# A change to a kernel

A Trainium2 kernel in raw Bass. Each change is traced through the code before it is run; then its result is given, and at the end why.

## The inputs

From the reference program:

~~~python
D_MODEL = 1024
BATCH = 1
SEQ = 128
DEPTH = 2
DEC_BATCH = 1
DEC_SEQ = 1024
PAST_LEN = 128
GRID_W = 64
HEAD_DIM = 64
ATT_HEADS = 8
ATT_KV_HEADS = 2
ATT_GROUP = ATT_HEADS // ATT_KV_HEADS
ATT_WIDTH = ATT_HEADS * HEAD_DIM
KV_WIDTH = ATT_KV_HEADS * HEAD_DIM
M_HEADS = 4
M_DIM = 64
M_WIDTH = M_HEADS * M_DIM
G_GROUPS = 4
G_WIDTH = D_MODEL - ATT_WIDTH - M_WIDTH
CHUNK = 128
Q_BLOCK = 128
D_FF = 4 * D_MODEL
ROPE_BASE = 10000.0
EPS = 1e-6
DEEPNORM_ALPHA = (2 * DEPTH) ** 0.25
DEEPNORM_BETA = (8 * DEPTH) ** -0.25
PROJ_SIZES = (ATT_WIDTH, KV_WIDTH, KV_WIDTH, M_WIDTH, M_WIDTH, M_WIDTH, M_WIDTH, 4 * M_HEADS, G_WIDTH, G_WIDTH)
PROJ_WIDTH = ATT_WIDTH + 2 * KV_WIDTH + 4 * M_WIDTH + 4 * M_HEADS + 2 * G_WIDTH
kernel_name = "hybrid_diffusion_prefix_step"
_drawn_inputs = setup_inputs
def setup_inputs(seed: int = 0) -> dict:
    key = jax.random.key(seed)
    ks = jax.random.split(key, 32)
    nrm = lambda k, shape, s: jax.random.normal(k, shape, jnp.float32) * s
    D = D_MODEL
    gate_off = jnp.array([0.0, 3.0, 0.0, 3.0], jnp.float32)[None, :, None]
    return {
        "x_prompt": nrm(ks[0], (BATCH, SEQ, D), 1.0),
        "x_sample": nrm(ks[1], (DEC_BATCH, DEC_SEQ, D), 1.0),
        "c": nrm(ks[2], (DEC_BATCH, D), 1.0),
        "cache_attn_k": nrm(ks[3], (DEC_BATCH, DEPTH, PAST_LEN, ATT_KV_HEADS, HEAD_DIM), 1.0),
        "cache_attn_v": nrm(ks[4], (DEC_BATCH, DEPTH, PAST_LEN, ATT_KV_HEADS, HEAD_DIM), 1.0),
        "state_mlstm_C": nrm(ks[5], (DEC_BATCH, DEPTH, 2, M_HEADS, M_DIM, M_DIM), 0.1),
        "state_mlstm_n": nrm(ks[6], (DEC_BATCH, DEPTH, 2, M_HEADS, M_DIM), 0.1),
        "state_mlstm_m": nrm(ks[7], (DEC_BATCH, DEPTH, 2, M_HEADS), 0.5),
        "c_ctx": nrm(ks[8], (D,), 1.0),
        "w_mod": nrm(ks[9], (DEPTH, D, 6 * D), 0.5 * D ** -0.5),
        "b_mod": nrm(ks[10], (DEPTH, 6 * D), 0.1),
        "w_in": nrm(ks[11], (DEPTH, D, PROJ_WIDTH), D ** -0.5),
        "q_norm_g": 1.0 + nrm(ks[12], (DEPTH, HEAD_DIM), 0.1),
        "k_norm_g": 1.0 + nrm(ks[13], (DEPTH, HEAD_DIM), 0.1),
        "mlstm_gate_b": gate_off + nrm(ks[14], (DEPTH, 4, M_HEADS), 0.3),
        "gmlp_ln_g": 1.0 + nrm(ks[15], (DEPTH, G_WIDTH), 0.1),
        "gmlp_ln_b": nrm(ks[16], (DEPTH, G_WIDTH), 0.02),
        "gmlp_ws": nrm(ks[17], (DEPTH, G_GROUPS, CHUNK, CHUNK), CHUNK ** -0.5),
        "gmlp_bs": 1.0 + nrm(ks[18], (DEPTH, G_GROUPS, CHUNK), 0.1),
        "w_out": nrm(ks[19], (DEPTH, D, D), DEEPNORM_BETA * D ** -0.5),
        "ln1_g": 1.0 + nrm(ks[20], (DEPTH, D), 0.1),
        "ln1_b": nrm(ks[21], (DEPTH, D), 0.02),
        "w_ff1": nrm(ks[22], (DEPTH, D, D_FF), D ** -0.5),
        "w_ff2": nrm(ks[23], (DEPTH, D_FF, D), DEEPNORM_BETA * D_FF ** -0.5),
        "ln2_g": 1.0 + nrm(ks[24], (DEPTH, D), 0.1),
        "ln2_b": nrm(ks[25], (DEPTH, D), 0.02),
    }
def setup_inputs(seed=0):
    import zlib
    import numpy as np
    out = dict(_drawn_inputs(seed))
    spreads = {}
    factors = {'cache_attn_k': 8.0,
     'cache_attn_v': 8.0,
     'state_mlstm_C': 8.0,
     'state_mlstm_n': 8.0,
     'state_mlstm_m': 8.0,
     'q_norm_g': 8.0,
     'gmlp_ln_g': 3.964,
     'gmlp_ln_b': 8.0,
     'gmlp_bs': 4.636}
    for name, (base, spread) in spreads.items():
        noise = np.random.default_rng([zlib.crc32(name.encode()), seed]).standard_normal(out[name].shape)
        drawn = base * np.exp(spread * noise) if base else spread * noise
        out[name] = jnp.asarray(drawn.astype(out[name].dtype))
    for name, factor in factors.items():
        out[name] = (out[name] * factor).astype(out[name].dtype)
    return out
~~~

## The kernel

This version passes the check below. Parts that the changes do not touch are left out, as marked.

~~~python
from contextlib import ExitStack
import numpy as np
import concourse.bass as bass
from concourse import mybir
ALU = mybir.AluOpType
ACT = mybir.ActivationFunctionType
AX = mybir.AxisListType
F32 = mybir.dt.float32
F32R = mybir.dt.float32r
P = 128
D = 1024
KT = D // P
SEQ = 128
DEC_SEQ = 1024
NS = DEC_SEQ // P
NT = NS + 1
TOK = NT * P
GRP = 3 * P
# ... lines 19 to 33 left out
ZQ, ZK, ZV = 0, 0, 128
# ... lines 35 to 37 left out
RAW = 4
ROWS = 36
VE = HD + 1
PV = 2 * VE
# ... lines 42 to 48 left out
START = 8
NSLOT = 11
NCH = 4
CHUNKS = NL * 3 * NCH
# ... lines 53 to 55 left out
def ring_order():
    def group(n):
        return [("w", n * SLOTS + j) for j in range(SLOTS)]
    out, m = [], NCH
    def chunks(n):
# ... lines 61 to 63 left out
        return [("m", c * KT + k) for c in range(m - n, m) for k in range(KT)]
# ... lines 65 to 73 left out
AT = {e: i for i, e in enumerate(RING)}
C_ID, C_MF, C_MB, C_BM, C_SEL, C_SELP = 0, 128, 256, 384, 514, 514 + 8 * 128
NCONST = C_SELP + 4 * 128
def hidden_blocks():
    out = []
    for m in range(HC // P):
        for ks in (range(KT // 2), range(KT // 2, KT)) if m in (0, 3) else (range(KT),):
            out += [(m, g, ks) for g in range(3)]
    return out
def first_blocks():
    lower, upper = range(KT // 2), range(KT // 2, KT)
    out = [(0, 0, lower), (0, 1, lower), (0, 0, upper), (0, 1, upper), (0, 2, range(KT))]
# ... lines 86 to 117 left out
def build(nc, x_in, cond, w_mod, m_slots, b_mod, w_slots, consts, rope, cache_k, cache_v, state0, row_in,
          qk_g, gln, ws_t, bs_t, ln_gb, y_out, k_out, v_out, c_out, n_out, m_out):
    x1_dram = nc.dram_tensor("x1_dram", (NT, P, D), F32, kind="Internal").ap()
    zq_dram = nc.dram_tensor("zq_dram", (NT, P, W), F32, kind="Internal").ap()
    zk_dram = nc.dram_tensor("zk_dram", (NT, P, W), F32, kind="Internal").ap()
    gate_dram = nc.dram_tensor("gate_dram", (NL, 2, 2, D), F32, kind="Internal").ap()
    with ExitStack() as ctx:
# ... lines 125 to 128 left out
        a_m = a_a + 2 * KT * TOK * 4
# ... lines 130 to 144 left out
        hf = put("hf", [3, D])
        modw = put("modw", [2, KT, W])
# ... lines 147 to 154 left out
        hf2 = put("hf2", [2, D])
# ... lines 156 to 174 left out
        hi = put("hi", [KT, TOK], F32R)
        lo = put("lo", [KT, TOK], F32R)
# ... lines 177 to 236 left out
        sc = put("sc", [KT, 2])
        sce = put("sce", [KT, 2])
        condt = put("condt", [KT, 2])
# ... lines 240 to 264 left out
        modb0 = put("modb0", [NCH, P])
# ... lines 266 to 268 left out
        ps = ctx.enter_context(nc.psum_tensor("ps", [P, 8, 512], F32))
        def sem(name):
            return ctx.enter_context(nc.semaphore(name))
        names = """passed const_ld mk_done mod_b_ld mod_b0_ld mod_st mod_ready silu_e mod_ps mod_row mod_tp mod_col phase_end
            w_hi_done w_lo_done w_used
            xT_ps hf_done hi_done h_done row_ld
# ... lines 275 to 283 left out
        S = dict((n, sem(n)) for n in names)
# ... lines 285 to 289 left out
        X_BANKS = ((3, 4), (5, 7))
# ... lines 291 to 328 left out
        def ff_chunks(l, i):
            if l:
                return []
            return [m for m in range(3 * NCH + FF_CHUNKS * i, 3 * NCH + FF_CHUNKS * (i + 1)) if m < CHUNKS]
        def stored(l):
            return 16 * 4 * NCH * (l + 1)
        def kind_of(m):
            return m // NCH % 3
        def split_hi(act, L, g, prev, js=range(SLOTS)):
# ... lines 338 to 344 left out
        def split_lo(dve, L, g, js=range(SLOTS)):
            for j in js:
                dve.wait_ge(S["w_hi_done"], slot(L, g, j) + 1)
                dve.tensor_tensor(w_lo[:, j, :], w_raw[:, j % RAW, :], w_hi[:, j, :].bitcast(F32),
                                  ALU.subtract).then_inc(S["w_lo_done"], 1)
        def col(L, which, kind, kt, g):
            c = which * 32 + (kind * 2 + kt // 4) * 8 + g * 4 + kt % 4
            return modc[:, c:c + 1]
# ... lines 353 to 356 left out
        def _(sp):
# ... lines 358 to 362 left out
            for n in range(2):
                sp.wait_ge(S["mod_ps"], KT * (n + 1))
                sp.dma_start(modw[:, n], w_mod[2 + n]).then_inc(mod_w_ld[n], 16)
            for j in range(3):
                sp.dma_start(acc[:, 3 * j:3 * j + 3], x_in[3 * j:3 * j + 3].rearrange("t p d -> p t d")).then_inc(x_ld[j], 16)
            for i, (kind, n) in enumerate(RING):
                if i >= RAW:
                    before, k = RING[i - RAW]
                    sp.wait_ge(S["w_lo_done" if before == "w" else "mod_ps"], k + 1)
                src = w_slots[n] if kind == "w" else m_slots[n - NCH * KT]
                sp.dma_start(w_raw[:, i % RAW, :], src).then_inc(w_ld[i % RAW], 16)
        @block.gpsimd
        def _(pool):
            pool.memset(half[:], -0.5)
            pool.sem_inc(S["h_done"], START)
            pool.sem_inc(S["sum_done"], START)
            pool.dma_start(modb0[:], b_mod[0:NCH].rearrange("c p f -> p c f")).then_inc(S["mod_b0_ld"], 16)
            pool.wait_ge(S["mk_done"], 1)
            pool.memset(ones[:], 1.0)
            def bias_of(m):
                if m > NCH:
                    pool.wait_ge(S["mod_row"], m)
                pool.dma_start(modb[:], b_mod[m]).then_inc(S["mod_b_ld"], 16)
            def gates_out(m):
                l, c = m // (3 * NCH), m % NCH
                pool.wait_ge(S["mod_row"], m + 1)
                own(pool)
                for j in range(4):
                    o = (j % 2) * W + c * P
                    pool.dma_start(gate_dram[l, j // 2, :, o:o + P], modr[32 * j:32 * j + 2, :]).then_inc(S["mod_st"], 16)
            def rstd(L, k, ap, n):
                pool.wait_ge(S["pow_in"], 3 * L + k + 1)
                return pool.tensor_tensor(ap, ap, half[:, 0:NT * n].rearrange("p (a b) -> p a b", b=n), ALU.pow)
            def deviation(n, t):
                r = rs[:, t:t + 1]
                pool.wait_ge(S["ln_sq"], n + 1)
# ... lines 399 to 412 stand in the diff
                pool.memset(qbd[:], 0.0).then_inc(S["ml_zero"], 1)
                pool.memset(vext[:], 1.0).then_inc(S["ml_zero"], 1)
                for m in range(NCH, 3 * NCH) if L == 0 else ():
                    bias_of(m)
                    if kind_of(m) == 2:
                        gates_out(m)
                pool.wait_ge(S["row_free"], L + 1)
                own(pool)
                pool.dma_start(cs[:, 0], state0[L]).then_inc(S["cs_ld"], 16)
                pool.memset(cs[:, 9], 0.0).then_inc(S["ml_zero"], 1)
                def spill(s_):
                    pool.wait_ge(S["z_done"], START + 45 * L + 27 + s_ + 1)
                    own(pool)
                    dst = zq_dram if s_ < NT else zk_dram
                    pool.dma_start(dst[s_ % NT], stg[:, s_ % 2]).then_inc(S["sp_out1" if s_ % 2 else "sp_out0"], 16)
                for s_ in range(2 * NT):
                    spill(s_)
                pool.wait_ge(S["z_ps"], START + 45 * (L + 1))
                own(pool)
                pool.dma_start(wst[:], ws_t[L]).then_inc(S["gm_ld"], 16)
                pool.dma_start(bst[:], bs_t[L]).then_inc(S["gm_ld"], 16)
                pool.dma_start(glnb[:], gln[L]).then_inc(S["gm_ld"], 16)
                pool.wait_ge(S["sp_out0"], 16 * NT * (L + 1))
                pool.wait_ge(S["sp_out1"], 16 * NT * (L + 1))
                pool.dma_start(vn[:], zk_dram[:, :, 2 * P:W].rearrange("t p d -> p t d")).then_inc(S["gm_ld"], 16)
                pool.dma_start(kvz[:], zk_dram[:, :, 0:2 * P].rearrange("t p d -> p t d")).then_inc(S["zk_ld"], 16)
                pool.wait_ge(S["cs_ready"], L + 1)
                own(pool)
                for d in range(2):
                    for h in range(MH):
                        part = slice((h % 2) * HD, (h % 2) * HD + HD)
                        pool.dma_start(c_out[L, d, h], cs[part, 10, d, h // 2, 0:HD]).then_inc(S["st_out"], 16)
                        pool.dma_start(n_out[L, d, h], cs[part, 10, d, h // 2, HD:VE]).then_inc(S["st_out"], 16)
                    pool.dma_start(m_out[L, d], mrow[32 * d:32 * d + MH, 3, NS:NT]).then_inc(S["st_out"], 16)
# ... lines 447 to 482 left out
                def step(t, g, nk, pk, nn, prep):
                    G, E, B, A = counts(L, t, g)
                    def added(k):
                        pool.wait_ge(S["ex_done"], START + E + k + 1)
                        pool.wait_ge(S["sum_done"], START + A + k - 1) if k > 1 else pool.wait_ge(S["pv_done"], START + B - PASSES)
                        pool.tensor_tensor(psm[:, g], psm[:, g] if k > 1 else pr[:, 0], pr[:, k], ALU.add).then_inc(S["sum_done"], 1)
# ... lines 489 to 513 left out
                pool.wait_ge(S["xT_ps"], 2 * NT * (L + 1))
                own(pool)
                pool.memset(acc[:], 0.0).then_inc(S["acc_zero"], 1)
                for m in range(3 * NCH, CHUNKS) if L == 0 else ():
# ... lines 518 to 544 left out
        def _(act):
# ... lines 546 to 548 left out
            act.activation(sce[:], condt[:], ACT.Exp, scale=-1.0).then_inc(S["silu_e"], 1)
            act.copy(idr[:], ident[:])
            act.copy(mkr[:], maskt[:]).then_inc(S["mk_done"], 1)
            def hi_of(t, src, count):
                act.wait_ge(S["hf_done"], START + count + 1)
                act.copy(hi[:, :, bass.ds(t * P, P)], src.rearrange("p (k c) -> p k c", c=P)).then_inc(S["hi_done"], 1)
            def squares(n, t, x, out):
                act.wait_ge(S["ln_mu"], n + 1)
                act.drain()
                act.activation(out, x, ACT.Square, bias=nmean[:, t:t + 1], accum_out=rs[:, t:t + 1]).then_inc(S["ln_sq"], 1)
            def modulated(L, t):
                n, u = 2 * NT * L + NT + t, t % 2
                act.wait_ge(S["xT_ps"], n + 1)
                act.wait_ge(S["h_done"], START + n - 1)
                for kt in range(KT // 2, KT):
                    act.activation(hf2[:, u, kt * P:(kt + 1) * P], ps[:, X_BANKS[u][1], (kt % 4) * P:(kt % 4 + 1) * P], ACT.Identity,
                                   bias=col(L, 1, 0, kt, int(t < NS)), scale=col(L, 1, 1, kt, int(t < NS)))
                act.drain()
                hi_of(t, hf2[:, u], n)
            def z_tile(L, c, t, dst, src):
                act.wait_ge(S["z_ps"], START + 45 * L + 9 * c + t + 1)
                act.copy(dst, src).then_inc(S["z_done"], 1)
            def values_m(L, n, done):
                act.copy(vexts[n % 2][:, :, 0:HD], z[:, n, ZVM:ZVM + 256].rearrange("p (h e) -> p h e", e=HD)).then_inc(S[done], 1)
            def states_v(L, n):
                act.wait_ge(S["z_done"], START + 45 * L + 18 + n + 1)
                act.wait_ge(S["u_ps"], START + NT * L + n - 1)
                if n == 0:
                    act.wait_ge(S["ml_zero"], 3 * L + 2)
                if n == 1:
                    act.wait_ge(S["row_free"], L + 1)
                    act.copy(vext2[:, :, HD:VE], ones[:, 0:MH].unsqueeze(2))
                values_m(L, n, "u_v")
            def weights(L, n, d):
                N = NT * L + n
                if d == 0:
                    act.wait_ge(S["u_ps"], START + NT * (L + 1))
                    act.wait_ge(S["m_num"], START + N - 1)
                    values_m(L, n, "m_st")
                else:
                    act.wait_ge(S["m_fin"], START + N - 1)
                    act.activation(ogs[n % 2][:], z[:, n, ZOM:ZOM + 256], ACT.Exp, scale=-1.0).then_inc(S["m_og"], 1)
                act.wait_ge(S["m_D"], START + 2 * N + d + 1)
                for h in range(MH):
                    ins = act.activation(wts[n % 2][:, d, h], ps[:, 3, h * P:(h + 1) * P], ACT.Exp,
                                         bias=cols[:, n, 0, d, h:h + 1])
# ... lines 595 to 601 stand in the diff
                act.wait_ge(S["row_ld"], 16 * L + 16)
                for g in range(3):
                    act.wait_ge(S["g_ps"], 3 * L + g + 1)
                    act.activation(ri[:, g * GRP:(g + 1) * GRP], ps[0:ROWS, 4 + g, 0:GRP], ACT.Identity, bias=rcon[:, 0:1])
                    ins = act.activation(rf[:, g * GRP:(g + 1) * GRP], ps[64:64 + ROWS, 4 + g, 0:GRP], ACT.Identity, bias=rcon[:, 1:2])
                ins.then_inc(S["gr_done"], 1)
                def turn(c):
                    split_hi(act, L, c + 1, (S["z_ps"], START + 45 * L + 9 * c + 9))
                for t in range(NT):
                    if t == NT - 1:
                        turn(0)
                    z_tile(L, 0, t, z[:, t, ZUG:ZUG + 256], ps[:, t % 2, 0:256])
                act.wait_ge(S["abs_row"], L + 1)
                act.activation(r_b[:], r_b[:], ACT.Exp, scale=-1.0)
                act.drain()
                act.activation(r_b[:], r_b[:], ACT.Ln, bias=1.0).then_inc(S["act_row"], 1)
                for t in range(NT):
                    if t == NT - 1:
                        turn(1)
                    z_tile(L, 1, t, z[:, t, 0:W], ps[:, (1 + t) % 2, :])
                    if t == 4:
                        act.wait_ge(S["dve_row"], L + 1)
                        act.activation(rf[:], rf[:], ACT.Exp)
                        act.activation(r_r[:], r_r[:], ACT.Exp)
                    if t == 5:
                        act.activation(r_d[:], r_d[:], ACT.Exp, scale=-1.0)
                        act.activation(mrow[:, 4], mrow[:, 4], ACT.Exp).then_inc(S["act_row"], 1)
                for t in range(NT):
                    if t == NT - 1:
                        turn(2)
                    z_tile(L, 2, t, z[:, t, W:2 * W], ps[:, t % 2, :])
                    states_v(L, t)
                for s_ in range(2 * NT):
# ... lines 635 to 644 left out
                for t in range(NT):
                    act.activation(vn[:, t], vn[:, t], ACT.Identity, bias=nbias[:, t:t + 1],
                                   scale=rs[:, t:t + 1]).then_inc(S["gm_x"], 1)
# ... lines 648 to 650 left out
                for v in range(HKV):
# ... lines 652 to 654 left out
                    ins = act.copy(vst[:, v, 9, 0:HD], kvz[:, NS, ZV + c:ZV + c + HD])
                ins.then_inc(S["v_st"], 1)
                with act.Fori(0, 5) as i:
                    for u in range(2):
                        n = 10 * L + 2 * i + u
                        k2 = bass.ds((2 * i + u) * P, P)
# ... lines 661 to 701 left out
                for t in range(NT):
                    act.wait_ge(S["yT_ps"], NT * L + t + 1)
                    for k in range(2):
                        ins = act.copy(hi[:, 4 * k:4 * k + 4, t * P:(t + 1) * P],
                                       ps[:, X_BANKS[t % 2][k], :].rearrange("p (a b) -> p a b", b=P))
                    ins.then_inc(S["y_hi"], 1)
# ... lines 708 to 744 left out
        def _(dve):
            dve.memset(modr[:], 0.0)
            for n in ("hf_done", "u_done", "m_qk", "m_sw", "m_fin", "gm_vn", "k_lo",
# ... lines 748 to 750 left out
            dve.tensor_scalar(sce[:], sce[:], 1.0, None, ALU.add)
            dve.drain()
            dve.reciprocal(sce[:], sce[:])
            dve.drain()
            dve.tensor_tensor(sc[:], sce[:], condt[:], ALU.mult).then_inc(S["mod_ready"], 1)
            def mod_rows(m, bank):
                dve.wait_ge(S["mod_ps"], KT * (m + 1))
                if m < NCH:
                    dve.wait_ge(S["mod_b0_ld"], 16)
                else:
                    dve.wait_ge(S["mod_b_ld"], 16 * (m - NCH + 1))
                if m:
                    before = [n for n in range(m) if kind_of(n) < 2]
                    dve.wait_ge(S["mod_tp"], len(before))
                    if kind_of(m - 1) == 2:
                        dve.wait_ge(S["mod_st"], 64 * (m - len(before)))
                own(dve)
                b = modb0[:, m] if m < NCH else modb
                for j in range(4):
                    r = slice(32 * j, 32 * j + 2)
                    ins = dve.tensor_tensor(modr[r, :], ps[r, bank, m % NCH * P:(m % NCH + 1) * P], b[r, :], ALU.add)
                ins.then_inc(S["mod_row"], 1)
            def mod_columns(m, bank):
                k, c = kind_of(m), m % NCH
                dve.wait_ge(S["mod_tp"], len([n for n in range(m + 1) if kind_of(n) < 2]))
                for j in range(4):
                    o = 32 * k + 8 * j + c
                    src = ps[:, bank, 32 * j:32 * j + 2]
                    if j < 2:
                        ins = dve.tensor_copy(modc[:, o:o + 5:4], src)
                    else:
                        ins = dve.tensor_scalar(modc[:, o:o + 5:4], src, 1.0, None, ALU.add)
                ins.then_inc(S["mod_col"], 1)
# ... lines 784 to 797 stand in the diff
                dve.drain()
                dve.tensor_scalar(nmean[:, t:t + 1], a, b, -1.0 / D, ALU.add, ALU.mult).then_inc(S["ln_mu"], 1)
            def normal(n, t, x, weights, done):
                dve.wait_ge(S["ln_sq"], n + 1)
                dve.scalar_tensor_tensor(x, x, nmean[:, t:t + 1], w_row(weights, 0), ALU.add, ALU.mult)
                dve.drain()
                dve.wait_ge(S["ln_rstd"], n + 1)
                dve.scalar_tensor_tensor(x, x, rs[:, t:t + 1], w_row(weights, 1), ALU.mult, ALU.add).then_inc(done, 1)
            def modulate2(L, t):
                n, u = 2 * NT * L + NT + t, t % 2
                dve.wait_ge(S["xT_ps"], n + 1)
                dve.wait_ge(S["h_done"], START + n - 1)
                for kt in range(KT // 2):
                    ins = dve.tensor_scalar(hf2[:, u, kt * P:(kt + 1) * P], ps[:, X_BANKS[u][0], kt * P:(kt + 1) * P],
                                            col(L, 1, 1, kt, int(t < NS)), col(L, 1, 0, kt, int(t < NS)), ALU.mult, ALU.add)
                ins.then_inc(S["hf_done"], 1)
# ... lines 814 to 822 stand in the diff
                        mod_rows(NCH + i, 3)
                        if kind_of(NCH + i) < 2:
                            mod_columns(NCH + i, 2)
                for part in range(3):
                    modulation(0, part)
                split_lo(dve, L, 1)
                dve.wait_ge(S["gr_done"], L + 1)
                dve.scalar_tensor_tensor(r_b[:], rf[:], -1.0, rf[:], ALU.mult, ALU.max).then_inc(S["abs_row"], 1)
                dve.memset(r_r[:], 1.0)
                dve.memset(r_d[:], 0.0)
                dve.memset(r_m[:], 0.0)
                dve.memset(mrow[:], 0.0)
                dve.drain()
                dve.memset(r_r[:, 0:TOK:P], 0.0)
                dve.wait_ge(S["act_row"], 2 * L + 1)
                dve.scalar_tensor_tensor(rf[:], rf[:], 0.0, r_b[:], ALU.min, ALU.subtract)
                dve.drain()
                F, Bk = slice(0, MH), slice(32, 32 + MH)
                dve.tensor_tensor_scan(r_b[F], r_r[F], rf[F], 0.0, ALU.mult, ALU.add)
                dve.tensor_tensor_scan(r_b[Bk, ::-1], r_r[Bk], rf[Bk, ::-1], 0.0, ALU.mult, ALU.add)
                dve.drain()
                dve.tensor_copy(r_d[F, P:DEC_SEQ:P], r_b[F, P - 1:DEC_SEQ - P:P])
                dve.tensor_copy(r_d[Bk, P - 1:DEC_SEQ - P:P], r_b[Bk, P:DEC_SEQ:P])
                dve.tensor_tensor(ri[:], ri[:], r_b[:], ALU.subtract)
                dve.drain()
                N = DEC_SEQ
                dve.tensor_tensor_scan(r_m[F, 0:N], r_d[F, 0:N], ri[F, 0:N], rcon[F, 2:3], ALU.add, ALU.max)
                dve.tensor_tensor_scan(r_m[F, N:TOK], r_d[F, N:TOK], ri[F, N:TOK], 0.0, ALU.add, ALU.max)
                dve.tensor_tensor_scan(r_m[Bk, N - 1::-1], r_d[Bk, N - 1::-1], ri[Bk, N - 1::-1], rcon[Bk, 2:3], ALU.add, ALU.max)
                dve.tensor_tensor_scan(r_m[Bk, TOK - 1:N - 1:-1], r_d[Bk, TOK - 1:N - 1:-1], ri[Bk, TOK - 1:N - 1:-1],
                                       0.0, ALU.add, ALU.max)
                dve.drain()
                dve.tensor_copy(mrow[F, 0], r_b[F, P - 1:TOK:P])
                dve.tensor_copy(mrow[Bk, 0], r_b[Bk, 0:TOK:P])
# ... lines 857 to 861 left out
                dve.tensor_tensor(mrow[:, 3], mrow[:, 0], mrow[:, 1], ALU.add)
# ... lines 863 to 866 left out
                dve.tensor_tensor(mrow[:, 4], mrow[:, 2], mrow[:, 1], ALU.subtract)
                v3 = lambda r: r[:].rearrange("p (c t) -> p c t", t=P)
                dve.tensor_tensor(v3(rf), v3(ri), b2(mrow[:, 1], P), ALU.subtract)
                dve.tensor_tensor(v3(r_r), b2(mrow[:, 2], P), v3(r_m), ALU.subtract)
                dve.tensor_tensor(r_d[:], r_b[:], r_m[:], ALU.add).then_inc(S["dve_row"], 1)
# ... lines 872 to 875 left out
                for a in range(3):
                    src = ps[:, 4 + a, 0:12 * ROWS].rearrange("p (b q r) -> p b q r", b=3, r=ROWS)
                    for d in range(2):
                        dve.tensor_copy(cols[:, 3 * a:3 * a + 3, :, d], src[:, :, :, 32 * d:32 * d + MH])
                for p_ in range(2):
                    dve.tensor_copy(dec[:, :, 0, p_], ps[:, 7, p_ * NT:p_ * NT + NS])
                    ins = dve.tensor_copy(dec[:, :, 1, p_], ps[:, 7, (2 + p_) * NT:(2 + p_) * NT + NS][:, ::-1])
                ins.then_inc(S["row_free"], 1)
                dve.drain()
                split_lo(dve, L, 2)
                def keys_w(n):
# ... lines 887 to 889 left out
                    for d in range(2):
                        ins = dve.scalar_tensor_tensor(kws[n % 2][:, d].rearrange("p (h e) -> p h e", e=HD),
                                                       z[:, n, ZKM:ZKM + 256].rearrange("p (h e) -> p h e", e=HD), M_SCALE,
                                                       b2(cols[:, n, 1, d], HD), ALU.mult, ALU.mult)
                    ins.then_inc(S["u_kw"], 1)
                def states(n, s_f, s_b):
                    dve.wait_ge(S["u_ps"], START + NT * L + n + 1)
                    for d, s_ in enumerate((s_f, s_b)):
                        for e in range(2):
                            a = slice(HD * e, HD * e + HD)
                            src = ps[a, 4 + 2 * (n % 2) + d, 0:2 * PV].rearrange("p (a b) -> p a b", b=PV)
                            ins = dve.tensor_copy(cs[a, s_, d], src[:, :, e * VE:(e + 1) * VE])
                    ins.then_inc(S["u_done"], 1)
# ... lines 903 to 918 left out
                for i in range(NS):
                    dve.tensor_tensor(tmp, flat(cs[:, i]), b2(dec[:, i].rearrange("p a b -> p (a b)"), VE), ALU.mult)
                    dve.drain()
                    ins = dve.tensor_tensor(flat(cs[:, i + 1]), flat(cs[:, i + 1]), tmp, ALU.add)
                    dve.drain()
                ins.then_inc(S["cs_ready"], 1)
                def turned(n):
# ... lines 926 to 928 left out
                    for e in range(2):
                        a = slice(HD * e, HD * e + HD)
# ... lines 931 to 933 left out
                def weighted(n):
# ... lines 935 to 938 left out
                    for d in range(2):
                        ins = dve.tensor_tensor(wt_[:, d].rearrange("p a b -> p (a b)"), ps[:, 2, :],
                                                wt_[:, d].rearrange("p a b -> p (a b)"), ALU.mult)
                    ins.then_inc(S["m_sw"], 1)
                    dve.wait_ge(S["m_og"], N + 1)
                    dve.tensor_scalar(og_[:], og_[:], 1.0, None, ALU.add)
                    dve.drain()
                    dve.reciprocal(og_[:], og_[:])
                def outputs_m(n):
# ... lines 948 to 953 left out
                    for d in range(2):
                        dve.tensor_tensor(hn[:, d], hn[:, d], v(4 + d), ALU.add)
# ... lines 956 to 965 left out
                    dve.tensor_tensor(hh[:, 0], hh[:, 0], hh[:, 1], ALU.add)
# ... lines 967 to 987 left out
                dve.tensor_scalar(rs[:], mv[:, :, 1], EPS, None, ALU.add).then_inc(S["pow_in"], 1)
                def normed_v(i):
# ... lines 990 to 993 left out
                    dve.tensor_tensor(v3, v3, spread(glnb[:, 1], 3), ALU.add).then_inc(S["gm_vn"], 1)
                def gated(i):
                    ug = z[:, 3 * i:3 * i + 3, ZUG:ZUG + 256]
                    dve.wait_ge(S["gm_ps"], 3 * L + i + 1)
                    for u in range(3):
                        dve.tensor_tensor(gs[:, u].rearrange("p (a b) -> p a b", b=HD),
                                          ps[:, 3 * (i % 2) + u, 0:256].rearrange("p (a b) -> p a b", b=HD),
                                          b2(bst[:], HD), ALU.add)
# ... lines 1002 to 1018 left out
                dve.tensor_reduce(ss[:, :, HQ:HQ + HKV], sk.rearrange("p (a b c) -> p a b c", b=HKV, c=HD), AX.X, ALU.add)
                dve.drain()
                k3 = ss[:, :, HQ:HQ + HKV]
                dve.tensor_scalar(k3, k3, 1.0 / HD, EPS, ALU.mult, ALU.add).then_inc(S["pow_in"], 1)
                for i in range(3):
# ... lines 1024 to 1026 left out
                    dve.tensor_reduce(ss[:, 3 * i:3 * i + 3, 0:HQ], sq[:].rearrange("p a (b c) -> p a b c", c=HD), AX.X, ALU.add)
                    dve.drain()
                q3 = ss[:, :, 0:HQ]
                dve.tensor_scalar(q3, q3, 1.0 / HD, EPS, ALU.mult, ALU.add).then_inc(S["pow_in"], 1)
# ... lines 1031 to 1033 left out
                def normed(t, nh, c0, k0, which, extra):
# ... lines 1035 to 1038 left out
                    dve.scalar_tensor_tensor(o_, o_, extra, spread(gq[:, which], nh), ALU.mult, ALU.mult)
                    dve.drain()
                def rotated(t, nh, a):
# ... lines 1042 to 1050 left out
                    dve.tensor_tensor(qd[:, a:a + nh, 0], qd[:, a:a + nh, 0], qd[:, a:a + nh, 1], ALU.add)
# ... lines 1052 to 1060 left out
                for v in range(HKV):
                    kv_ = kn4[:, 0:NS, v]
                    dve.tensor_tensor(kd[:, 0:NS, v, 0], kv_, rp[:, :, 0], ALU.mult)
                    for r in range(2):
                        h_ = slice(r * HD // 2, (r + 1) * HD // 2)
# ... lines 1066 to 1069 left out
                for v in range(HKV):
                    dve.tensor_tensor(kd[:, 0:NS, v, 0], kd[:, 0:NS, v, 0], kd[:, 0:NS, v, 1], ALU.add)
                for tile, src in ((NS, kvt[:, 0]), (NT, kn[:, NS])):
                    dve.tensor_copy(kd[:, tile], src.rearrange("p (a b) -> p a b", b=HD).unsqueeze(2)
                                    .broadcast_to([P, HKV, 2, HD]))
                dve.drain()
                for v in range(HKV):
                    ins = dve.tensor_copy(kd[:, 0:NS, v, 1], kd[:, 0:NS, v, 0])
                ins.then_inc(S["kd_done"], 1)
                with dve.Fori(0, 5) as i:
                    for u in range(2):
                        n = 2 * i + u
                        dve.wait_ge(S["k_hi"], 10 * L + n + 1)
                        dve.tensor_copy(kst2[0:HD, :, bass.ds(n * P, P)], kst[0:HD, :, bass.ds(n * P, P)])
                        dve.tensor_tensor(kst[HD:P, :, bass.ds(n * P, P)], ps[HD:P, u, 0:2 * P].rearrange("p (a b) -> p a b", b=P),
                                          q_hi[HD:P, u, 0:2].bitcast(F32), ALU.subtract).then_inc(S["k_lo"], 1)
# ... lines 1086 to 1095 left out
                def queries_lo(G, g):
                    dve.wait_ge(S["q_hi_done"], G + 1)
                    dve.tensor_tensor(q_lo[0:HD, g], ps[0:HD, 7, :].rearrange("p (a b) -> p a b", b=P),
                                      q_hi[0:HD, g].bitcast(F32), ALU.subtract).then_inc(S["q_lo_done"], 1)
# ... lines 1100 to 1103 left out
                def outputs(t, g, G, nk):
# ... lines 1105 to 1108 left out
                    if nk > 1:
                        dve.tensor_reduce(rinv[:], s4, AX.X, ALU.add)
# ... lines 1111 to 1114 left out
                        dve.tensor_tensor(o3, o3, o4[:, :, 0:HD], ALU.add)
# ... lines 1116 to 1134 left out
                for g in range(2):
                    queries(0, g)
                queries_lo(NG * L, 0)
                for h in range(HG):
                    maximum(NG * L, 0, h, NT)
                walk(dve, L, step)
                outputs(NS, 1, NG * (L + 1) - 1, 1)
                phase(dve, L, 4)
                def y_low(t):
                    dve.wait_ge(S["y_hi"], NT * L + t + 1)
                    for k in range(2):
                        r = (slice(None), slice(4 * k, 4 * k + 4), slice(t * P, (t + 1) * P))
                        ins = dve.tensor_tensor(lo[r], ps[:, X_BANKS[t % 2][k], :].rearrange("p (a b) -> p a b", b=P),
                                                hi[r].bitcast(F32), ALU.subtract)
                    ins.then_inc(S["y_lo"], 1)
                def residual(n, t):
                    k = 18 * L + 9 * n + t
                    g = int(t < NS)
                    dve.wait_ge(S["o_out"], START + k + 1)
                    dve.tensor_tensor(lnt[:, (n + t) % 2], ps[:, t % 3, :], gate[:, g, n * W:(n + 1) * W], ALU.mult)
                    dve.drain()
                    r = x_half(t, n)
                    dve.scalar_tensor_tensor(r, r, ALPHA, lnt[:, (n + t) % 2], ALU.mult, ALU.add,
                                             accum_out=mv[:, t, n:n + 1]).then_inc(S["xr_half"], 1)
                y_low(0)
                y_low(1)
                for t in range(NT):
                    if t + 2 < NT:
                        y_low(t + 2)
                    if t == 0:
                        dve.wait_ge(S["xa_ld"], 16 * 5 * (L + 1))
                    if t == NT - 1:
                        split_lo(dve, L, 6)
# ... lines 1168 to 1177 stand in the diff
                    residual(1, t)
                    negated_mean(t, mv[:, t, 0:1], mv[:, t, 1:2])
                    if t == NT - 1:
                        split_lo(dve, L, 7, range(RAW))
                    if t:
                        normal1(t - 1)
                    if t >= 5:
                        low2(t - 5)
                    if t >= 4:
                        modulate2(L, t - 4)
                low2(4)
                modulate2(L, 5)
                normal1(NT - 1)
                low2(5)
                modulate2(L, 6)
                split_lo(dve, L, 7, range(RAW, SLOTS))
                for t in range(7, NT):
                    modulate2(L, t)
                    low2(t - 1)
                low2(NT - 1)
                def hidden(i, b):
                    n = 12 * (NFF * L + i) + b
                    dve.wait_ge(S["r_done"], START + n + 1)
                    dve.tensor_tensor(fsq[:, b % 2], fr[:, b % 2], fr[:, b % 2], ALU.mult)
                    dve.drain()
                    r = (slice(None), slice((b % 3) * GRP, (b % 3 + 1) * GRP))
                    dve.wait_ge(S["fhi_done"], n + 1)
                    dve.tensor_tensor(f_lo[b // 3][r], fsq[:, b % 2], f_hi[b // 3][r].bitcast(F32), ALU.subtract).then_inc(S["flo_done"], 1)
                def summed(i, s_, by_halves):
                    n = 18 * (NFF * L + i) + s_
                    t, h_ = output_blocks(by_halves)[s_]
                    dve.wait_ge(S["f_ps"], START + n + 1)
                    a = acc[:, t, h_ * W:(h_ + 1) * W]
                    dve.tensor_tensor(a, a, ps[:, 3 + s_ % 3, :], ALU.add).then_inc(S["f_acc"], 1)
# ... lines 1212 to 1240 left out
                for t in range(NT + 1):
                    if t < NT:
# ... lines 1243 to 1251 left out
                        dve.scalar_tensor_tensor(a, x1t[:, t], ALPHA, a, ALU.mult, ALU.add, accum_out=mv[:, t, 0:1])
# ... lines 1253 to 1259 left out
        def _(pe):
# ... lines 1261 to 1266 left out
            def mod_slots(m, ks, bank):
                c = m % NCH
                if m and ks[0] == 0:
                    pe.wait_ge(S["mod_row"], m)
                for k in ks:
                    if m < NCH:
                        src = modw[:, m % 2, k]
                        pe.wait_ge(mod_w_ld[m % 2], 16 * (m // 2 + 1))
                    else:
                        n = m * KT + k
                        src = w_raw[:, AT["m", n] % RAW]
                        pe.wait_ge(w_ld[AT["m", n] % RAW], landed("m", n))
                    for j in range(4):
                        mm = pe.matmul(ps[32 * j:32 * j + 2, bank, c * P:(c + 1) * P], sc[:, k, :], src[:, j * P:(j + 1) * P],
                                       start=(k == 0), stop=(k == KT - 1))
                    mm.then_inc(S["mod_ps"], 1)
            def mod_turn(m, bank):
                pe.wait_ge(S["mod_row"], m + 1)
                before = len([n for n in range(m) if kind_of(n) < 2])
                if before:
                    pe.wait_ge(S["mod_col"], before)
                pe.transpose(ps[:, bank, 0:98], modr[0:98, :], ident[0:98, 0:98]).then_inc(S["mod_tp"], 1)
            for m in range(NCH):
                mod_slots(m, range(KT), 6)
                mod_turn(m, 7)
            def product(out, a_hi, a_lo, b_hi, b_lo, first, last, used=None):
                mm = pe.matmul(out, a_hi, b_hi, start=first, stop=False)
                if used is not None:
                    mm.then_inc(used, 1)
                pe.matmul(out, a_hi, b_lo, start=False, stop=False)
                return pe.matmul(out, a_lo, b_hi, start=False, stop=last)
            def dense(L, g, t, bank, cols_, wait_w, last_tile, done):
                out = ps[:, bank, 0:cols_]
                a = slice(t * P, (t + 1) * P)
                for k in range(KT):
                    if wait_w:
                        pe.wait_ge(S["w_lo_done"], slot(L, g, k) + 1)
                    mm = product(out, hi[:, k, a], lo[:, k, a], w_hi[:, k, 0:cols_], w_lo[:, k, 0:cols_],
                                 k == 0, k == KT - 1, S["w_used"] if last_tile and k else None)
                mm.then_inc(done, 1)
            for L in range(NL):
# ... lines 1308 to 1314 stand in the diff
                phase(pe, L, 0)
                for g in range(3):
                    a = slice(g * GRP, (g + 1) * GRP)
                    for k in range(KT):
                        if g == 0:
                            pe.wait_ge(S["w_lo_done"], slot(L, 0, k) + 1)
                        mm = product(ps[:, 4 + g, 0:GRP], w_hi[:, k, 256:384], w_lo[:, k, 256:384], hi[:, k, a], lo[:, k, a],
                                     k == 0, k == KT - 1)
                    mm.then_inc(S["g_ps"], 1)
                def modulation(c, t):
                    here = Z_CHUNKS.get(c, ()) if L == 0 else ()
                    if not here or t == 0:
                        return
                    n, w_ = (2, 4) if len(here) == 3 else (3, 3)
                    i, at = (t - 1) // n, (t - 1) % n * w_
                    if i < len(here):
                        mod_slots(NCH + here[i], range(at, min(at + w_, KT)), 3)
                    if 0 < i <= len(here) and at == 0 and kind_of(NCH + here[i - 1]) < 2:
                        mod_turn(NCH + here[i - 1], 2)
                def rows_T():
                    pe.wait_ge(S["act_row"], 2 * L + 2)
                    own(pe)
                    for t in range(NT):
                        for q, r in enumerate((ri, rf, r_r, r_d)):
                            o = (t % 3) * 4 * ROWS + q * ROWS
                            pe.transpose(ps[:, 4 + t // 3, o:o + ROWS], r[:, t * P:(t + 1) * P], ident[0:ROWS, 0:ROWS])
                    pe.wait_ge(S["ml_ld"], 32 * L + 32)
                    for j in range(4):
                        mm = pe.matmul(ps[:, 7, j * NT:(j + 1) * NT], selp[0:ROWS, j], mrow[:, 4], start=True, stop=True)
                    mm.then_inc(S["rt_ps"], 1)
                def states(n):
                    pe.wait_ge(S["u_v"], NT * L + n + 1)
                    pe.wait_ge(S["u_kw"], NT * L + n + 1)
                    pe.wait_ge(S["u_done"], START + NT * L + n - 1)
# ... lines 1349 to 1439 left out
                def scores_T(G, E, g, j, nk, pk):
# ... lines 1441 to 1444 left out
                    k2 = slice((j if nk == NT else NT) * P, (j + 1 if nk == NT else NT + 1) * P)
# ... lines 1446 to 1523 left out
                def y_turned(t):
                    pe.wait_ge(S["y_lo"], START + NT * L + t - 1)
                    for k in range(KT):
# ... lines 1527 to 1529 left out
                def x_turned(t):
                    pe.wait_ge(S["xr_done"], NT * L + t + 1)
                    pe.wait_ge(S["hi_done"], 2 * NT * L + NT + t - 1)
                    for k in range(KT):
                        mm = pe.transpose(ps[:, X_BANKS[t % 2][k // 4], (k % 4) * P:(k % 4 + 1) * P], x_half(t, k // 4)[:, (k % 4) * P:(k % 4 + 1) * P], ident[:])
                    mm.then_inc(S["xT_ps"], 1)
# ... lines 1536 to 1548 left out
                def modulation(i, part, k):
                    for m in ff_chunks(L, i)[part:part + 1]:
                        if k in range(KT):
                            mod_slots(m, range(k, k + 1), 6)
                        if k == KT + 1 and kind_of(m) < 2:
                            mod_turn(m, 7)
                def first_product(i):
                    for m, g, ks in hidden_blocks() if i else first_blocks():
                        b = 3 * m + g
                        if not i and not m and not ks[0]:
                            x_turned(6 + g)
                            pe.wait_ge(S["h_done"], START + 2 * NT * L + NT + 3 * g + 3)
                        n = 12 * (NFF * L + i) + b
                        a = slice(g * GRP, (g + 1) * GRP)
                        if ks[0] == 0:
                            pe.wait_ge(S["r_done"], START + n - 2)
                        for k in ks:
                            if b == 0:
                                pe.wait_ge(S["w_lo_done"], slot(L, 2 * i + 7, k) + 1)
                            freed = b == 11 and k not in (0, KT // 2) or b == 9 and k == KT // 2
                            mm = product(ps[:, g, 0:GRP], w_hi[:, k, m * P:(m + 1) * P], w_lo[:, k, m * P:(m + 1) * P],
                                         hi[:, k, a], lo[:, k, a], k == 0, k == KT - 1, S["w_used"] if freed else None)
                        if ks[-1] < KT - 1:
# ... lines 1572 to 1574 left out
                def second_product(i, by_halves):
                    order = output_blocks(by_halves)
                    for s_, (t, hf_) in enumerate(order):
                        n = 18 * (NFF * L + i) + s_
                        a = slice(t * P, (t + 1) * P)
# ... lines 1580 to 1600 left out
def layout(x_prompt, x_sample, c, cache_attn_k, cache_attn_v, state_mlstm_C, state_mlstm_n, state_mlstm_m,
# ... lines 1602 to 1607 left out
    out["cond"] = np.stack([a["c_ctx"].reshape(KT, P), a["c"].reshape(KT, P)], -1).transpose(1, 0, 2)
    wm = a["w_mod"].reshape(NL, KT, P, 12, NCH, P)[:, :, :, np.array(HALVES)].transpose(0, 3, 5, 1, 2, 4, 6)
    wm = wm.reshape(CHUNKS, KT, P, W)
    out["w_mod"] = wm[0:NCH].transpose(0, 2, 1, 3)
    out["m_slots"] = wm[NCH:].reshape((CHUNKS - NCH) * KT, P, W)
    bm = a["b_mod"].reshape(NL, 12, NCH, P)[:, np.array(HALVES)].transpose(0, 1, 3, 2, 4).reshape(CHUNKS, 4, P)
# ... lines 1614 to 1623 left out
    for l in range(NL):
        groups = [first[l], np.concatenate([qm[l], km[l]], -1), np.concatenate([vm[l], om[l]], -1), qa[l],
                  np.concatenate([ka[l], va[l], vg[l]], -1), a["w_out"][l][:, :W], a["w_out"][l][:, W:]]
        groups = [g.reshape(KT, P, W) for g in groups]
        for i in range(NFF):
            groups.append(a["w_ff1"][l][:, i * HC:(i + 1) * HC].reshape(KT, P, W))
# ... lines 1630 to 1675 left out
~~~

## The check

Each version is built for the chip and then run in the instruction-level simulator with its race detector on. The run must end, and the outputs must be finite and agree with the reference within bounds. A version can fail by a data race, a semaphore race, a deadlock, NaN or inf, wrong values, a read of memory that it has not written, or a refusal by the build. The simulator fills memory that was never written with NaN and refuses most reads of bytes that still belong to an earlier tile.

## Change 1, to the kernel above

~~~diff
--- before.py
+++ after.py
@@ -399,14 +399,8 @@
                 pool.tensor_scalar(r, r, 1.0 / D, EPS, ALU.mult, ALU.add)
                 pool.drain()
                 pool.tensor_tensor(r, r, half[:, 0:1], ALU.pow).then_inc(S["ln_rstd"], 1)
-            def lo_of(t, src, count):
-                pool.wait_ge(S["hi_done"], count + 1)
-                pool.tensor_tensor(lo[:, :, bass.ds(t * P, P)], src.rearrange("p (k c) -> p k c", c=P),
-                                   hi[:, :, bass.ds(t * P, P)].bitcast(F32), ALU.subtract).then_inc(S["h_done"], 1)
             for L in range(NL):
                 pool.dma_start(rcon[:], row_in[L]).then_inc(S["row_ld"], 16)
-                for t in range(NT):
-                    lo_of(t, hf[:, t % 3], 2 * NT * L + t)
                 phase(pool, L, 0)
                 pool.dma_start(selc[:], consts[:, C_SEL:C_SEL + 8 * P].rearrange("p (a b) -> p a b", b=P)).then_inc(S["ml_ld"], 16)
                 pool.dma_start(selp[:], consts[:, C_SELP:C_SELP + 4 * P].rearrange("p (a b) -> p a b", b=P)).then_inc(S["ml_ld"], 16)
@@ -595,7 +589,14 @@
                 ins.then_inc(S["m_w"], 1)
             for L in range(NL):
                 for t in range(NT):
-                    hi_of(t, hf[:, t % 3], 2 * NT * L + t)
+                    n, u = 2 * NT * L + t, t % 3
+                    act.wait_ge(S["xT_ps"], n + 1)
+                    act.wait_ge(S["h_done"], START + n - 2)
+                    for kt in range(KT // 2, KT):
+                        act.activation(hf[:, u, kt * P:(kt + 1) * P], ps[:, 2 * u + 1, (kt % 4) * P:(kt % 4 + 1) * P], ACT.Identity,
+                                       bias=col(L, 0, 0, kt, int(t < NS)), scale=col(L, 0, 1, kt, int(t < NS)))
+                    act.drain()
+                    hi_of(t, hf[:, u], n)
                     if not L and t in (5, NT - 1):
                         split_hi(act, 0, 0, None, range(RAW) if t == 5 else range(RAW, SLOTS))
                 phase(act, L, 0)
@@ -784,14 +785,19 @@
             for m in range(NCH):
                 mod_rows(m, 6)
                 mod_columns(m, 7)
-            def modulate(L, n, which, dst, u, g):
-                dve.wait_ge(S["xT_ps"], 2 * NT * L + n + 1)
-                dve.wait_ge(S["h_done"], START + 2 * NT * L + n - 2)
-                for kt in range(KT):
-                    ins = dve.tensor_scalar(dst[:, u, kt * P:(kt + 1) * P],
-                                            ps[:, 2 * u + kt // 4, (kt % 4) * P:(kt % 4 + 1) * P],
-                                            col(L, which, 1, kt, g), col(L, which, 0, kt, g), ALU.mult, ALU.add)
+            def modulate1(L, t):
+                n, u = 2 * NT * L + t, t % 3
+                dve.wait_ge(S["xT_ps"], n + 1)
+                dve.wait_ge(S["h_done"], START + n - 2)
+                for kt in range(KT // 2):
+                    ins = dve.tensor_scalar(hf[:, u, kt * P:(kt + 1) * P], ps[:, 2 * u, kt * P:(kt + 1) * P],
+                                            col(L, 0, 1, kt, int(t < NS)), col(L, 0, 0, kt, int(t < NS)), ALU.mult, ALU.add)
                 ins.then_inc(S["hf_done"], 1)
+            def low(n, t, src):
+                c = slice(t * P, (t + 1) * P)
+                dve.wait_ge(S["hi_done"], n + 1)
+                dve.tensor_tensor(lo[:, :, c], src.rearrange("p (k c) -> p k c", c=P),
+                                  hi[:, :, c].bitcast(F32), ALU.subtract).then_inc(S["h_done"], 1)
             def b2(ap, n):
                 return ap.unsqueeze(len(ap.shape)).broadcast_to([*ap.shape, n])
             def negated_mean(t, a, b):
@@ -814,9 +820,12 @@
             for L in range(NL):
                 dve.drain()
                 for t in range(NT):
-                    modulate(L, t, 0, hf, t % 3, int(t < NS))
+                    modulate1(L, t)
+                    if t:
+                        low(2 * NT * L + t - 1, t - 1, hf[:, (t - 1) % 3])
                     if not L and t in (5, NT - 1):
                         split_lo(dve, 0, 0, range(RAW) if t == 5 else range(RAW, SLOTS))
+                low(2 * NT * L + NS, NS, hf[:, NS % 3])
                 phase(dve, L, 0)
                 def modulation(c, part):
                     for i in Z_CHUNKS.get(c, ())[part:part + 1] if L == 0 else ():
@@ -1168,10 +1177,7 @@
                     residual(0, t)
                 dve.wait_ge(S["xb_ld"], 16 * 3 * (L + 1))
                 def low2(t):
-                    c = slice(t * P, (t + 1) * P)
-                    dve.wait_ge(S["hi_done"], 2 * NT * L + NT + t + 1)
-                    dve.tensor_tensor(lo[:, :, c], hf2[:, t % 2].rearrange("p (k c) -> p k c", c=P),
-                                      hi[:, :, c].bitcast(F32), ALU.subtract).then_inc(S["h_done"], 1)
+                    low(2 * NT * L + NT + t, t, hf2[:, t % 2])
                 def normal1(t):
                     normal(2 * NT * L + t, t, x_row(t), lnb, S["xr_done"])
                 for t in range(NT):
@@ -1308,7 +1314,8 @@
                 for t in range(NT):
                     if t % 3 == 0:
                         pe.wait_ge(x_ld[t // 3], 16)
-                    pe.wait_ge(S["hf_done"], START + 2 * NT * L + t - 2)
+                    if L or t > 2:
+                        pe.wait_ge(S["hi_done"], 2 * NT * L + t - 2)
                     for k in range(KT):
                         mm = pe.transpose(ps[:, 2 * (t % 3) + k // 4, (k % 4) * P:(k % 4 + 1) * P], acc[:, t, k * P:(k + 1) * P], ident[:])
                     mm.then_inc(S["xT_ps"], 1)
~~~

### Trace

1. The diff, hunk by hunk.
 - Pool: `lo_of` and its per-tile loop go. Pool no longer reads `hf`/`hi`, writes `lo` or increments `h_done` per tile.
 - ACT: for each tile it now waits on `xT_ps` and `h_done`. It applies scale and bias for kt 4..7 from bank `2*u+1` into `hf[:, u]`, reading `modc` through `col`, then drains and calls `hi_of`.
 - DVE: `modulate` (8 slices) becomes `modulate1` (kt 0..3, bank `2*u`), and a new `low` writes `lo` and increments `h_done`.
 - DVE loop: `modulate1(t)`, then `low` of t-1, with a last `low` for NS.
 - `low2` now calls `low`.
 - PE: the wait on `hf_done` becomes `hi_done >= 2*NT*L + t - 2`, skipped for L=0 and t<=2.

2. Does the count of `h_done` stay right? Pool gave 9 per layer here, and DVE gave 9 more from `low2`. Now `low` runs for t-1 = 0..7 and then NS = 8, which is 9. The total is still 18 per layer, and the initial START=8 still comes from pool's `sem_inc`. Indices such as `2*NT*L + NT + t` inside `low` give `hi_done >= n+1`, the old values. This closes.

3. Can the three engines wait in a circle?
 - At L=0, t=0, PE fills banks 0 and 1 and raises `xT_ps` to 1. DVE does kt 0..3 and raises `hf_done` to 9. ACT does kt 4..7, waits `hf_done >= 9` and raises `hi_done` to 1.
 - DVE at t=1 runs `modulate1(1)`, then waits `hi_done >= 1`. That depends only on tile 0.
 - PE at t=3 waits `hi_done >= 1`, and at t=8 `hi_done >= 6`. ACT at t=3 waits `h_done >= 9`, raised by `low(0)` during DVE's t=1.
 - At the last trip, `low(8)` waits `hi_done >= 9`, given by ACT's tile 8. At L=1, t=0, PE waits `hi_done >= 16`, below the 18 of layer 0.
 No cycle appears.

4. Are the banks and `hf` slots reused safely?
 - Tile 3 reuses banks 0 and 1. PE waits `hi_done >= 1`. ACT raises it after its own reads of bank 1 and after `hf_done >= 9`, which DVE's last read of bank 0 raised. `hf` is written by both engines in separate halves.
 - ACT reads odd banks and DVE even banks of the same u. With u = 0, 1, 2 the two never share a bank.
 - Slot 0 of `hf` is rewritten at tile 3. ACT waits `h_done >= 9`, meaning `low(0)` has completed, and DVE waits for the same value. In the middle, tile 5 waits for 11, meaning `low(2)`.
 Both reuses are ordered.

5. Is the read of `hf` by `hi_of` ordered after both writers? DVE's half is covered by `hf_done >= START+n+1`. ACT's own half is followed by `act.drain()`. `low` reads `hf` after `hi_done`, which ACT's copy raises after both. Its DVE half is also complete by then, since that same copy waited for `hf_done`. This closes.

6. Are the operands legal? ACT takes PSUM input, SBUF output and `[P,1]` scale and bias, which the Trainium skill's ScalarE page allows as per-partition pointer operands. The DVE subtract has two SBUF inputs over all partitions, starting in the same quadrant. The weight splitting inserted at t=5 follows the tile work on both engines: `split_hi` on ACT depends on loads, and `split_lo` on DVE depends on `w_hi_done`. Nothing here refuses.

7. The remaining new access is ACT reading `modc`. Which columns, who writes them, and what orders the read?
 - For L=0, t=0, g=1, kt=7, `col(0,0,0,7,1)` gives 0 + 1*8 + 4 + 3 = 15, and the scale `col(0,0,1,7,1)` gives 3*8 + 4 + 3 = 31.
 - The writer is DVE's `mod_columns(m, 7)` with o = 8*j + c, covering o and o+4. For column 15, j=1, c=3; for 31, j=3, c=3. Thus m=3 writes both. kt=4, 5, 6 come from m=0, 1, 2.

8. What does ACT wait for before tile 0's slices? `xT_ps >= 1` and `h_done >= START - 2` = 6. The second is met by pool's initial increment of 8, which says nothing of DVE. Everything hangs on whether `xT_ps` carries `mod_columns(3)`.
 - PE's last step before the tiles is `mod_turn(3, 7)`. It waits `mod_row >= 4` and, with `before` = 3, `mod_col >= 3`. So `mod_columns` 0, 1 and 2 are ordered before the tile transposes, and kt 4..6 are safe.
 - `mod_columns(3)` itself waits for `mod_tp >= 4`, raised by that very transpose. It then runs four small DVE writes and raises `mod_col` to 4.
 - PE at L=0, t=0 waits only for `x_ld[0] >= 16` before its eight transposes and `xT_ps`. The removed wait, `hf_done >= START - 2`, was no help at t=0 either. The x load in SP waits at most `mod_ps >= 16`, which is earlier still.

9. Is there another wait on ACT that could close it? The printed statements before the L loop are `sce`, `idr` and `mkr`, then definitions. The left-out lines 546 to 548 precede `sce`, whose `silu_e` feeds `mod_ready` and so the modulation matmuls, so a wait there for `mod_col` would block its own cause. Inside the trip, `hi_of` waits for `hf_done >= 9`, which DVE raises after `mod_columns(3)`, but this stands after the four activations. It protects tiles 1 onwards, not tile 0. Before the change only DVE read these columns, on the engine that wrote them, with `dve.drain()` between.

10. What would be seen? After the fourth modulation transpose, DVE makes four tiny writes while PE makes eight transposes and ACT then does three slices before kt=7. The write probably lands first, so values may well be right and NaN is unlikely. Still, no semaphore joins DVE's writes of columns 15 and 31 to ACT's first read of them.

11. At L=1 the same read uses chunks 12..15, computed in layer 0's feed-forward phase, with many exchanges before the layer turns. The left-out lines decide the details, but no fault shows there.

12. Weighing: counts, slots, banks and progress all hold. The one open access is ACT's tile 0, kt=7 read of `modc` against DVE's `mod_columns(3)`, unordered on every schedule. The forecast is that the race detector reports a data race on SBUF; a read of unwritten columns is the less likely face of the same gap.

Verdict before the run: it fails with a data race (chance of passing: 6 in 100).

### Result

The version failed with a data race.

~~~text
RaceCondition: Single-core race (core 0)
READ(modc_124) without proper synchronization with prior op WRITE(modc_124) which is DVE instruction #34, but this READ is only synchronized with DVE instructions through #32.
Prior Instruction I-6289 : DVE TensorCopy out=[dt.float32@modc_124_set+11:[[64, 128], [4, 2]]] in=[dt.float32@ps_set+3616:[[4096, 128], [1, 2]]] 
Current Instruction I-2283 : ACT Activation out=[dt.float32@hf_53_set+896:[[3072, 128], [1, 128]]] in=[dt.float32@ps_set+896:[[4096, 128], [1, 128]], dt.float32@modc_124_set+15:[[64, 128], [1, 1]], dt.float32@modc_124_set+31:[[64, 128], [1, 1]], 0] func=ActivationFunctionType.Identity 
~~~

## Trying a fix

Steps 8 and 9 found this. The cited `modc` operands at +15 and +31 belong to the current ACT activation, kt=7 of tile 0. The prior DVE TensorCopy at +11 with step 4 is `mod_columns(3, 7)`, j=1, columns 11 and 15. ACT needs a `mod_col` wait before its slices.

~~~diff
--- before.py
+++ after.py
@@ -589,4 +589,5 @@
                 ins.then_inc(S["m_w"], 1)
             for L in range(NL):
+                act.wait_ge(S["mod_col"], NCH * (2 * L + 1))
                 for t in range(NT):
                     n, u = 2 * NT * L + t, t % 3
~~~

The wait asks for 4 at layer 0, which `mod_columns(3, 7)` raises after its writes, and 12 at layer 1, which covers chunks 12 to 15. Neither DVE step needs a later ACT tile, so no circle appears. The later increments come from DVE in order. What remains is a hidden second fault, most likely memory under `hf` that ACT now writes at layer 1, ordered by left-out lines. That risk looks small. Chance of passing: 88 in 100.

The patched version passed the check.

The run confirms that the wait on `mod_col` before ACT's tile loop removes the race and that nothing behind it fails, though the patched version was not run on a chip. It cures the fault and keeps every part of the change. ACT gives up only a start of the layer's tiles ahead of those column writes. The layer 1 count of 12 was not tested alone. That memory under `hf` might be at risk at layer 1 was a guess at left-out lines; the pass shows no such fault.

## Why change 1 failed

The rule comes from the code and the message: a read on one engine of what another wrote must be ordered after the last write by a semaphore wait that stands before the read. The wait may count that write itself, or an increment on another engine that is itself ordered after the write, as `xT_ps` is for the writes of `mod_columns` 0 to 2. In the passing kernel only DVE read `modc` here, on its own queue and after `dve.drain()`. The new wait counts the increment on the last column write.

A chip has no order there either: the Trainium skill's overview says engines synchronise only through semaphores and calls unsynchronised access a real hazard. Stale scales are possible, though likely rare; this was not run.

The trace in hindsight. Step 8 decided it, with step 7's columns and step 9's finding that `hi_of` waits too late; all three hold. Step 9's claim about a wait in lines 546 to 548 leans on an unprinted DVE wait for `silu_e`; the race report settles that no such wait protects the read. Step 11 left layer 1 open on left-out lines. The patched version waits there too, so its pass does not settle whether that wait was needed. The same pass supports, for the simulator, the closings of steps 2 to 6 on counts, progress and slots.

To carry over. When part of a computation moves to another engine, list its small operands too, such as scale and bias columns, and trace for the very first trip which semaphore carries their last write to the new reader. A wait placed after the first use, or one met by an initial increment, does not order it.
